# A change to a kernel

A Trainium2 kernel in Tile. Each change is traced through the code before it is run; then its result is given, and at the end why.

## The inputs

From the reference program:

~~~python
D_MODEL = 2048
BATCH = 1
SEQ = 256
DEPTH = 1
CHUNK = 64
D_MIX = D_MODEL
NORM_EPS = 1e-6
DSA_WIDTH = D_MIX // 2
DSA_HEAD_DIM = 128
DSA_HEADS = DSA_WIDTH // DSA_HEAD_DIM
IDX_HEADS = 16
IDX_DIM = 64
TOPK_MAX = 256
ROPE_THETA = 10000.0
RWKV_WIDTH = D_MIX - DSA_WIDTH
RWKV_HEAD_DIM = 64
RWKV_HEADS = RWKV_WIDTH // RWKV_HEAD_DIM
DECAY_LORA = 64
AICL_LORA = 64
GATE_LORA = 160
GN_EPS = 64e-5
N_GROUPS = 4
EXPERTS_PER_GROUP = 4
N_EXPERTS = N_GROUPS * EXPERTS_PER_GROUP
TOP_K_IN_GROUP = 2
D_EXPERT = 512
DSA_SPLITS = (DSA_WIDTH, DSA_WIDTH, DSA_WIDTH, IDX_HEADS * IDX_DIM, IDX_DIM, IDX_HEADS)
RWKV_SPLITS = (RWKV_WIDTH, DECAY_LORA, RWKV_WIDTH, RWKV_WIDTH, AICL_LORA, GATE_LORA)
DSA_COLS = sum(DSA_SPLITS)
RWKV_COLS = sum(RWKV_SPLITS)
IN_COLS = DSA_COLS + RWKV_COLS
A_HEADS = 8
A_EXPAND = 128
A_HEAD_V = 128
A_WIDTH = A_HEADS * A_EXPAND
A_CHUNK = 16
B_GROUPS = ((128, 1), (512, 4), (2048, 16))
B_HEADS_PER_GROUP = 4
B_HEAD_DIM = 64
C_WIDTH = 768
def setup_inputs(seed=0):
    out = dict(first_inputs(seed))
    for name, value in second_inputs(seed + 1).items():
        if name != "x":
            out[name + "_2"] = value
    return out
def setup_inputs(seed=0):
    import zlib
    import numpy as np
    out = dict(_drawn_inputs(seed))
    spreads = {}
    factors = {'q_gain': 7.277,
     'k_gain': 8.0,
     'k_k': 22.336,
     'k_a': 3.0,
     'ln_x_w': 6.824,
     'ln_x_b': 26.91,
     'b_route_group': 8.0,
     'b_route_expert': 29.315,
     'rel_bias_2': 49.662,
     'mix_norm_pre_2': 5.194,
     'mix_norm_post_2': 86.251,
     'b_gate_2': 37.926,
     'hgrn_norm_w_2': 53.989,
     'conv_b_2': 64.0,
     'conv_ln_g_2': 200.0,
     'conv_ln_b_2': 200.0,
     'mlp_norm_pre_2': 21.656,
     'mlp_norm_post_2': 88.651,
     'g_ffn': 4.797}
    for name, (base, spread) in spreads.items():
        noise = np.random.default_rng([zlib.crc32(name.encode()), seed]).standard_normal(out[name].shape)
        drawn = base * np.exp(spread * noise) if base else spread * noise
        out[name] = __import__('jax').numpy.asarray(drawn.astype(out[name].dtype))
    for name, factor in factors.items():
        out[name] = (out[name] * factor).astype(out[name].dtype)
    return out
~~~

## The kernel

This version passes the check below. Parts that the changes do not touch are left out, as marked.

~~~python
import math
from contextlib import ExitStack
import numpy as np
import concourse.bass as bass
import concourse.tile as tile
from concourse import mybir
F32 = mybir.dt.float32
F32R = mybir.dt.float32r
I32 = mybir.dt.int32
AF = mybir.ActivationFunctionType
ALU = mybir.AluOpType
AX = mybir.AxisListType.X
PSUM = bass.MemoryType.PSUM
DRAM = bass.MemoryType.DRAM
P = 128
T = 256
# ... lines 17 to 23 stand in the diff
    out, c = [], 0
# ... lines 25 to 33 left out
class Cat:
    def __init__(self):
        self.at, self.parts, self.n = {}, [], 0
    def add(self, name, a):
        a = np.asarray(a, np.float32)
        a = a.reshape(P, -1)
        self.at[name] = (self.n, a.shape[1])
        self.parts.append(a)
        self.n += a.shape[1]
    def array(self):
        return np.ascontiguousarray(np.concatenate(self.parts, 1))
KT_IN = 2
W_IN_WIDTHS = [384] + [512] * 6 + [512] * 8
def consts_first():
# ... lines 48 to 54 stand in the diff
    incl = same(64) & (s <= t)
    c.add("m_lm", np.stack([strict, incl], 1))
    c.add("m_16", same(16) & (s < t))
    c.add("m_16b", same(16))
    c.add("m_32", same(32) & (s % 32 < 16) & (t % 32 >= 16))
    c.add("m_64", same(64) & (s % 64 < 32) & (t % 64 >= 32))
    c.add("eye16", np.broadcast_to(np.eye(16)[None], (P, 16, 16)))
    scan = (np.arange(512) % 64 != 0)
    c.add("scan", np.broadcast_to(scan[None], (P, 512)))
    tok = np.arange(2)[None, :, None] * P + p[:, None, None]
    for nm, d in (("q", 128), ("i", 64)):
        half = d // 2
        inv = np.float32(10000.0) ** (-np.arange(half, dtype=np.float32) * np.float32(2.0 / d))
# ... lines 68 to 76 stand in the diff
    mu = i["rwkv_shift_mix"].reshape(-1)
# ... lines 78 to 88 left out
def rwkv_order(w):
    dsa, rw = w[:, :4176], w[:, 4176:]
    q, k, v, qi, ki, wi = np.split(dsa, np.cumsum([1024, 1024, 1024, 1024, 64]), axis=1)
# ... lines 92 to 103 left out
class Chunks:
    def __init__(self, tiles):
        self.tiles = tiles
    def __getitem__(self, at):
        p, k, c = at
        return self.tiles[k // 2][p, k % 2, c]
class Kern:
    def __init__(self, ctx, tc, a, cat, par, dbg=None):
# ... lines 112 to 114 left out
        self.cpool = ctx.enter_context(tc.tile_pool(name="cpool", bufs=1))
        self.plin = ctx.enter_context(tc.tile_pool(name="plin", bufs=4, space=PSUM))
        self.pmix = ctx.enter_context(tc.tile_pool(name="pmix", bufs=4, space=PSUM))
        self.dpool = ctx.enter_context(tc.tile_pool(name="dpool", bufs=1, space=DRAM))
# ... lines 119 to 125 stand in the diff
        nc.gpsimd.memset(self.neg01[0:1], 0.0)
    def const_tile(self, name, v, n=1):
        t = self.cpool.tile([P, n], F32, name=name)
        self.nc.gpsimd.memset(t, v)
        return t
    def dump(self, name, ap):
        if name in self.dbg:
            self.nc.sync.dma_start(self.dbg[name], ap)
# ... lines 134 to 136 left out
    def mix(self):
        self.n_mix += 1
        return self.pmix.tile([P, 512], F32, tag="mix", name=f"mix{self.n_mix}")
    def load_cat(self, pool, cat, src, tag, names=None):
# ... lines 141 to 143 left out
    def weights(self, src, off, width, kt, t, name, src_ap=None):
        nc = self.nc
        raw = self.wpool.tile([P, kt, width], F32, tag="raw", bufs=self.raw_bufs, name=f"raw_{name}_{t}")
# ... lines 147 to 165 left out
        ps = [self.lin() for _ in range(nch)]
# ... lines 167 to 176 left out
    def lin_a(self, src, off, width, kt, nk, xT, evac, name, ps=None, k0=0, first=True, last=True):
# ... lines 178 to 201 left out
        nc.vector.tensor_scalar(ms, ss, scale, eps, op0=ALU.mult, op1=ALU.add)
        rs = pool.tile([P, n], F32, tag=name + "rs", name=name + "rs")
# ... lines 204 to 207 left out
        ss = pool.tile([P, 2], F32, tag="nt_ss", name=name + "ss")
# ... lines 209 to 212 left out
        rs = self.rstd(pool, ss, 1.0 / D, 1e-6, 2, "nt")
# ... lines 214 to 235 left out
    def slot(self, shape, name, dtype=F32):
        n = int(np.prod(shape[1:])) * 4
        for size, bufs in self.slots:
            if n <= size:
                return self.mpool.tile(list(shape), dtype, tag=f"s{size}", bufs=bufs, name=name)
# ... lines 241 to 250 stand in the diff
        nc = self.nc
        t = pool.tile([P, T], F32, tag="sh_t", bufs=2, name=name + "t")
        nc.scalar.copy(t, ps[:, T:])
# ... lines 254 to 258 left out
    def head_sums(self, pool, src, name):
        nc = self.nc
        ps = self.mix()
        v = ps[:, :8].rearrange("p (b h) -> p b h", b=2)
        for c in range(2):
            for tb in range(2):
# ... lines 265 to 278 stand in the diff
            fc = c0 + c
            cs = slice(c * P, c * P + P)
            ps = self.mix()
            nc.tensor.matmul(ps[:, :T], lw[:, 0, cs], tdw, start=True, stop=True)
# ... lines 283 to 288 stand in the diff
            cs = slice(c * P, c * P + P)
# ... lines 290 to 295 stand in the diff
        nc.vector.tensor_sub(cx, cum, sw)
        gx, gm, ig = t2("gx"), t2("gm"), t2("ig")
# ... lines 298 to 303 stand in the diff
        for c in range(2):
            sc = pf("k_k")[:, c0 + c:c0 + c + 1]
# ... lines 306 to 311 stand in the diff
        ps = self.mix()
        rnx = t2("rnx", shape=(P, 2, 4, 64))
        nc.gpsimd.tensor_copy(rnx, rn[:, :, :, None].to_broadcast([P, 2, 4, 64]))
        for c in range(2):
# ... lines 316 to 329 stand in the diff
        km, kh = t2("km"), t2("kh")
        for c in range(2):
            fc = c0 + c
            nc.vector.tensor_scalar(km[:, c], a[:, c], pf("k_a")[:, fc:fc + 1], self.omka[:, fc:fc + 1],
# ... lines 334 to 350 stand in the diff
                for tb in range(2):
                    n = (c * 2 + tb) * P
                    nc.tensor.transpose(ps[:, n:n + P], src(c, tb), ident)
# ... lines 354 to 368 stand in the diff
            for tb in range(2):
# ... lines 370 to 388 stand in the diff
        nc.sync.dma_start(cp, sc1.rearrange("u b s t -> (u b) s t"))
        tp = t2("tp", shape=(64, 2, 16, 16))
        nc.vector.tensor_copy(tp[:, 0], cf("eye16").rearrange("p (i m) -> p i m", i=16)[:64])
        tmp = t2("fs", shape=(64, 16, 16))
        for i in range(1, 16):
# ... lines 394 to 399 stand in the diff
        for x in range(2):
            sc2 = self.dpool.tile([8, 8, 16, 16], F32, tag=f"sc2{x}", bufs=2, name=f"sc2_{q}_{x}")
# ... lines 402 to 404 left out
            full = t2(f"T{x}", shape=(P, 8, P))
            nc.vector.tensor_mul(full.rearrange("p u (d t) -> p u d t", t=16),
# ... lines 407 to 415 stand in the diff
                ps = self.mix()
                for j in range(4):
                    u = h * 4 + j
                    nc.tensor.matmul(ps[:, j * P:j * P + P], lhs[:, u], rhs[:, u], start=True, stop=True)
                d = dst[:, h * 4:h * 4 + 4].rearrange("p u t -> p (u t)")
                if add is None:
# ... lines 422 to 448 stand in the diff
            psv = ps.rearrange("p (c b t) -> p c b t", c=2, b=2)
            for c in range(2):
                for tb in range(2):
                    nc.tensor.matmul(psv[:, c, tb], a_tm[:, c, tb], trf[:, (c * 2 + tb) * 2 + i],
# ... lines 453 to 461 stand in the diff
        for n in range(4):
            tb, hb = n // 2, slice((n % 2) * 64, (n % 2) * 64 + 64)
            if n:
                ps = self.mix()
                psv = ps[:, :T].rearrange("p (c i v) -> p c i v", c=2, i=2)
                for c in range(2):
# ... lines 468 to 473 stand in the diff
                for c in range(2):
                    nc.tensor.matmul(psv[:, c], b_tm[hb, c, tb],
                                     uv[hb, c, tb].rearrange("p i v -> p (i v)"), start=True, stop=False)
                    nc.tensor.matmul(psv[:, c], k_tm[hb, c, tb], v_tm[hb, c, tb], start=False, stop=True)
                for i in range(2):
                    hp = slice(i * 64, i * 64 + 64)
                    for c in range(2):
                        gl = gl4[hp, c, n:n + 1]
                        if n == 0:
                            nc.vector.tensor_scalar_mul(st[1][hp, c, i], psv[hp, c, i], gl)
# ... lines 484 to 499 stand in the diff
                        hb = slice(h * 64, h * 64 + 64)
# ... lines 501 to 508 stand in the diff
        mu = t2("mu", shape=(P, 2, 4))
        nc.vector.tensor_reduce(mu, yt, axis=AX, op=ALU.add)
# ... lines 511 to 526 stand in the diff
            nc.vector.tensor_mul(y2[:, tb].rearrange("p (c i) v -> p c i v", c=2), vv, bb)
        nc.vector.tensor_add(yt, yt, y2)
        ps = self.mix()
        psv = ps.rearrange("p (c b t) -> p c b t", c=2, b=2)
# ... lines 531 to 543 stand in the diff
        lora = self.lora
        def ev(c, ps):
            self.shift_evac(pool, ps, pf("mu_lora")[:, c:c + 1], lora[:, c], f"lo{c}")
        self.lin_b(src, 0, 384, KT_IN, xT, ev, "lora")
        tdw = pool.tile([P, T], F32, name="tdw")
        nc.scalar.activation(tdw, lora[:, 0], AF.Tanh)
# ... lines 550 to 565 stand in the diff
            off += D * 512
        return off, Chunks(yT)
    def rope_heads(self, dst, src, tabs, nh, half, tmp):
        nc = self.nc
        x = src.rearrange("p (h d) -> p h d", h=nh)
        y = dst.rearrange("p (h d) -> p h d", h=nh)
        t = tmp.rearrange("p (h d) -> p h d", h=nh)
        x1, x2 = x[:, :, :half], x[:, :, half:]
        bc = lambda v: v[:, None, :].to_broadcast([P, nh, half])
        nc.vector.tensor_mul(y[:, :, :half], x1, bc(tabs[0]))
        nc.vector.tensor_mul(t[:, :, :half], x2, bc(tabs[1]))
        nc.vector.tensor_mul(y[:, :, half:], x2, bc(tabs[2]))
        nc.vector.tensor_mul(t[:, :, half:], x1, bc(tabs[3]))
        nc.vector.tensor_sub(y[:, :, :half], y[:, :, :half], t[:, :, :half])
# ... lines 580 to 592 stand in the diff
        ki = self.slot((P, 2, P), "ki")
        ps = self.mix()
        for tb in range(2):
            nc.tensor.transpose(ps[:, tb * P:tb * P + P], lora[:, 2, tb * P:tb * P + P], ident)
        nc.scalar.copy(ki.rearrange("p b d -> p (b d)"), ps[:, :T])
        wi = pool.tile([P, 2, 16], F32, name="wi")
# ... lines 599 to 601 left out
        for tb in range(2):
# ... lines 603 to 645 stand in the diff
        cs = cf("cosq").rearrange("p (b d) -> p b d", b=2)
        sn = cf("sinq").rearrange("p (b d) -> p b d", b=2)
        tabs = self.slot((P, 2, 4, 64), name + "tab")
        g1 = gt[:, None, :64].to_broadcast([P, 2, 64])
        g2 = gt[:, None, 64:].to_broadcast([P, 2, 64])
        nc.vector.tensor_mul(tabs[:, :, 0], cs, g1)
# ... lines 652 to 676 stand in the diff
            psT = self.mix()
            for tb in range(2):
                n = (tb + 1) * P
                ps = self.mix()
                nc.tensor.matmul(ps[:, :n], qT[h // 4][:, h % 4, tb * P:tb * P + P], kT[h // 4][:, h % 4, :n], start=True, stop=True)
                lg = self.slot((P, T), f"lg{h}_{tb}")
                mx = pool.tile([P, 1], F32, tag="mx", bufs=3, name=f"mx{h}_{tb}")
                nc.vector.scalar_tensor_tensor(lg[:, :n], ps[:, :n], rs[:, tb, h:h + 1], sel[:, tb, :n],
                                               op0=ALU.mult, op1=ALU.add)
                nc.vector.tensor_reduce(mx, lg[:, :n], axis=AX, op=ALU.max, negate=True)
                z = pool.tile([P, 1], F32, tag="z", bufs=3, name=f"z{h}_{tb}")
                nc.scalar.activation(lg[:, :n], lg[:, :n], AF.Exp, bias=mx, accum_out=z)
                nc.vector.reciprocal(z, z)
                nc.vector.tensor_scalar_mul(lg[:, :n], lg[:, :n], z)
                for sb in range(tb + 1):
# ... lines 692 to 699 stand in the diff
            if h % 2 == 0:
                ys.append(self.slot((P, 2, 512), f"yd{h}", F32R))
# ... lines 702 to 708 stand in the diff
        def pair(name, dst):
# ... lines 710 to 735 stand in the diff
# ... lines 736 to 747 left out
        nc.vector.tensor_reduce(mx, v, axis=AX, op=ALU.max)
# ... lines 749 to 753 left out
        nc.vector.tensor_reduce(mw, oh, axis=AX, op=ALU.max)
# ... lines 755 to 757 left out
        nc, cf = self.nc, self.cm
# ... lines 759 to 770 left out
            ss = tp.tile([P, 2], F32, name="ss")
# ... lines 772 to 807 left out
        nc.vector.tensor_reduce(mx, g, axis=AX, op=ALU.max)
        nc.vector.tensor_sub(eg, g, bc4(mx))
        nc.scalar.activation(eg, eg, AF.Exp)
        nc.vector.tensor_reduce(pg, eg, axis=AX, op=ALU.add)
# ... lines 812 to 816 left out
        for tb in range(2):
            nc.vector.tensor_mul(me[:, tb], ev[:, tb], og[:, tb, None, :].to_broadcast([P, 4, 4]))
        le = t("le", 2, 4)
        nc.vector.tensor_reduce(le, me, axis=AX, op=ALU.add)
        mx2 = t("mx2", 2)
        nc.vector.tensor_reduce(mx2, le, axis=AX, op=ALU.max)
        nc.vector.tensor_sub(le, le, bc4(mx2))
        nc.scalar.activation(le, le, AF.Exp)
        o1, v1 = self.first_max(pool, le, w4, 4, "o1")
# ... lines 826 to 834 left out
        sel, gate, s2 = t("sel", 2, 16), t("gate", 2, 16), t("s2", 2, 16)
        gk = lambda x, tb: x[:, tb].rearrange("p (g k) -> p g k", g=4)
        for tb in range(2):
# ... lines 838 to 841 left out
        for tb in range(2):
# ... lines 843 to 847 left out
        ps = self.mix()
# ... lines 849 to 858 left out
        ps = self.mix()
        for tb in range(2):
# ... lines 861 to 875 left out
        ps = self.mix()
# ... lines 877 to 927 left out
        src = self.a["w_e"]
# ... lines 929 to 950 left out
    def experts(self, pool, x, ident, hh, hl, sel, pos, aux):
# ... lines 952 to 955 left out
        src = self.a["w_e"]
# ... lines 957 to 981 left out
        for tb in range(2):
            for cg in range(4):
                cs = slice(cg * 512, cg * 512 + 512)
                yb = pool.tile([P, 2, 512], F32, tag="yb", bufs=2, name=f"yb{tb}{cg}")
# ... lines 986 to 994 stand in the diff
        self.nc.scalar.activation(self.cact, self.pc("c"), AF.Silu)
    def ada_part(self, part, done):
# ... lines 997 to 1019 left out
        src = self.a["b_ada"]
# ... lines 1021 to 1125 left out
        for tb in range(2):
# ... lines 1127 to 1158 left out
        ps = self.mix()
# ... lines 1160 to 1228 left out
        ps = self.mix()
# ... lines 1230 to 1235 left out
        ps = self.mix()
        for tb in range(2):
# ... lines 1238 to 1240 left out
        rs = self.rstd(pool, ps[:, :2], 1.0 / 768, 1e-6, 2, "cvr")
# ... lines 1242 to 1244 left out
        for tb in range(2):
# ... lines 1246 to 1257 left out
    def mixers(self, hT, ya, yb, yc, ident):
        nc, tc = self.nc, self.tc
        src = self.a["w_in_2"]
# ... lines 1261 to 1306 left out
        with ExitStack() as outer:
            pb = outer.enter_context(tc.tile_pool(name="bc", bufs=1, reuse_waits="tile"))
# ... lines 1309 to 1349 left out
        src = self.a["b_gate"]
# ... lines 1351 to 1376 left out
    def resid(self, pool, x, o, ss, gain, name, then=None):
        nc = self.nc
        s2 = pool.tile([P, 2], F32, name=name + "s2")
        nc.vector.tensor_reduce(s2, ss, axis=AX, op=ALU.add)
        rs = self.rstd(pool, s2, 1.0 / D, 1e-6, 2, name)
        for tb in range(2):
# ... lines 1383 to 1409 left out
        for qt in range(4):
# ... lines 1411 to 1495 left out
def second_block(kn, tc, x, out, ident, xspill):
    nc = kn.nc
    with ExitStack() as ctx:
        ada = ctx.enter_context(tc.tile_pool(name="ada", bufs=1, reuse_waits="tile"))
# ... lines 1500 to 1556 left out
def first_mixers(kn, tc, x, ident):
    nc, a = kn.nc, kn.a
    with ExitStack() as ctx:
        cp = ctx.enter_context(tc.tile_pool(name="c1", bufs=1))
        kn.wpool = ctx.enter_context(tc.tile_pool(name="w1", bufs=1))
        kn.raw_bufs, kn.hl_bufs = 4, 2
        kn.cf = kn.load_cat(cp, kn.cat, a["cst1"], "cst1")
        kn.pf = kn.load_cat(cp, kn.par, a["par1"], "par1")
        xs = ExitStack()
        xp = xs.enter_context(tc.tile_pool(name="xp", bufs=1, side="right"))
        xT = xp.tile([P, KC, 512], F32R, name="xT")
        kn.lora = cp.tile([P, 3, T], F32, name="lora")
        with tc.tile_pool(name="nrm1", bufs=1, reuse_waits="tile") as np_:
# ... lines 1570 to 1573 left out
        kn.mpool = mp = ctx.enter_context(tc.tile_pool(name="mx", bufs=1, reuse_waits="tile"))
        kn.slots = SLOTS
# ... lines 1576 to 1578 left out
# ... lines 1579 to 1589 stand in the diff
        if not xs:
            xp = ctx.enter_context(tc.tile_pool(name="res", bufs=1, side="right", reuse_waits="tile"))
            xs.append(xp.tile([P, 2, D], F32, name="x"))
        return xs[0]
    first_mixers(kn, tc, x, ident)
    with ExitStack() as c2:
        cm = c2.enter_context(tc.tile_pool(name="c2", bufs=1, reuse_waits="tile"))
        kn.wpool = c2.enter_context(tc.tile_pool(name="w2", bufs=1, reuse_waits="tile"))
        kn.raw_bufs, kn.hl_bufs = 4, 3
        kn.cm = kn.load_cat(cm, consts_moe(), a["cst2"], "cst2")
        kn.moe(x(), ident)
    with ExitStack() as c3:
        cp = c3.enter_context(tc.tile_pool(name="c3", bufs=1, reuse_waits="tile"))
        kn.wpool = c3.enter_context(tc.tile_pool(name="w3", bufs=1, reuse_waits="tile"))
        kn.raw_bufs, kn.hl_bufs = 4, 2
        kn.cs2 = kn.load_cat(cp, consts_second(), a["cst3"], "cst3")
        kn.pc = kn.load_cat(cp, PAR3, a["par3"], "par3")
        second_block(kn, tc, x(), out, ident, None)
PAR1 = PAR3 = None
def layout(inputs):
# ... lines 1610 to 1619 left out
# ... lines 1620 to 1626 stand in the diff
        cst2=consts_moe().array(), g_ffn=f["g_ffn"],
# ... lines 1628 to 1650 left out
~~~

## The check

Each version is built for the chip and then run in the instruction-level simulator with its race detector on. The run must end, and the outputs must be finite and agree with the reference within bounds. A version can fail by a data race, a semaphore race, a deadlock, NaN or inf, wrong values, a read of memory that it has not written, or a refusal by the build. The simulator fills memory that was never written with NaN and refuses most reads of bytes that still belong to an earlier tile. Tile gives a tile its slot at its first write; tiles of one tag take their slots in the order in which the code first writes them, while other ready work may be reordered; a deadlock over slots is found when the kernel is built. The race detector takes semaphore waits and drains, with what follows from them, as order. Queue order serves between TensorE's matmuls and transposes, except in the row-tile case below; on another engine it does not order a compute instruction's write after an earlier compute instruction's read, whatever the distance. It also counts as data races, when nothing orders them, two engines on one PSUM bank and 32-partition quadrant, reads included; two matmuls from different row tiles of one tiling mode into one bank and quadrant; and two Pool instructions in which different Q7 cores both read or both write the same 16 partitions, the cores being counted from each operand's start partition. A wait on an engine's compute instruction covers its earlier compute instructions. Most reads of SBUF or PSUM bytes last written under another tensor's name are refused, padding included.

## Change 1, to the kernel above

~~~diff
--- before.py
+++ after.py
@@ -17,7 +17,7 @@
 D = 2048
 KC = 16
 NEG = -1.0e30
-SLOTS = ((64, 12), (512, 6), (1024, 8), (2048, 18), (4096, 16))
+SLOTS = ((64, 8), (512, 2), (1024, 3), (2048, 15), (4096, 13))
 KAPPA = math.exp(-0.5)
 def pack_cols(w, widths, kt):
     k = w.shape[0]
@@ -48,7 +48,6 @@
     c = Cat()
     p = np.arange(P)
     s, t = p[:, None], p[None, :]
-    c.add("ident", np.eye(P))
     c.add("bsel", (p[:, None] // 64 == np.arange(2)[None]))
     same = lambda n: (s // n == t // n)
     strict = same(64) & (s < t)
@@ -68,9 +67,10 @@
         ang = tok.astype(np.float32) * inv.astype(np.float32)[None, None, :]
         c.add("cos" + nm, np.cos(ang.astype(np.float64)))
         c.add("sin" + nm, np.sin(ang.astype(np.float64)))
-    key = np.arange(T)[None, None, :]
-    c.add("fill", np.where(key < (tok // 64 + 1) * 64, 0.0, NEG))
     return c
+def fill_const():
+    tok = np.arange(2)[None, :, None] * P + np.arange(P)[:, None, None]
+    return np.where(np.arange(T)[None, None, :] < (tok // 64 + 1) * 64, 0.0, NEG)
 def params_first(i):
     c = Cat()
     c.add("g_mix", cols(i["g_mix"]))
@@ -119,7 +119,8 @@
         self.cat, self.par = cat, par
         self.n_lin = self.n_mix = self.n_t = 0
         self.sub = 1024
-        self.bg = None
+        self.lanes = {n: [] for n in ("rwkv", "dsa", "ada")}
+        self.width = dict(rwkv=2)
         self.half = self.const_tile("half", -0.5, 16)
         self.ones = self.const_tile("ones", 1.0, P)
         self.neg01 = self.const_tile("neg01", -1.0)
@@ -241,10 +242,6 @@
         raise ValueError(name)
     def rwkv_setup(self, pool):
         nc = self.nc
-        self.bbd = pool.tile([P, 2, 2, 2, P], F32, name="bbd")
-        self.kbd = pool.tile([P, 2, 2, 2, P], F32, name="kbd")
-        nc.gpsimd.memset(self.bbd, 0.0)
-        nc.gpsimd.memset(self.kbd, 0.0)
         self.omka = pool.tile([P, 8], F32, name="omka")
         nc.vector.tensor_scalar(self.omka, self.pf("k_a"), -1.0, 1.0, op0=ALU.mult, op1=ALU.add)
     def shift_evac(self, pool, ps, mu, out, name):
@@ -265,14 +262,14 @@
                 nc.tensor.matmul(v[:, tb, 2 * c:2 * c + 2], src[:, c, tb * P:tb * P + P],
                                  self.cf("bsel"), start=True, stop=True)
         return v
-    def rwkv_quarter(self, pool, q, kvr, tdw, sdg, da_rows):
+    def rwkv_quarter(self, pool, q, kvr, tdw, sdg, da_rows, done):
         nc, cf, pf = self.nc, self.cf, self.pf
         k, v, r = kvr
-        ident = cf("ident")
+        ident = self.ident
         c0 = 2 * q
         def t2(tag, shape=(P, 2, T)):
             return self.slot(shape, f"rk{tag}{q}")
-        lw = t2("lw", shape=(P, 4, T))
+        lw = pool.tile([P, 4, T], F32, tag="lw", bufs=1, name=f"lw{q}")
         nc.sync.dma_start(lw, self.a["w_lora"][q])
         sw, a = t2("sw"), t2("a")
         for c in range(2):
@@ -283,6 +280,7 @@
             nc.tensor.matmul(ps[:, T:], lw[:, 1, cs], da_rows, start=True, stop=True)
             nc.scalar.activation(sw[:, c], ps[:, :T], AF.Sigmoid, bias=pf("w0")[:, fc:fc + 1])
             nc.scalar.activation(a[:, c], ps[:, T:], AF.Sigmoid, bias=pf("a0")[:, fc:fc + 1])
+        yield
         g = t2("g")
         ps = self.mix()
         for c in range(2):
@@ -290,6 +288,7 @@
             nc.tensor.matmul(ps[:, c * T:c * T + T], lw[:, 2, cs], sdg[:, 0], start=True, stop=False)
             nc.tensor.matmul(ps[:, c * T:c * T + T], lw[:, 3, cs], sdg[:, 1], start=False, stop=True)
         nc.scalar.copy(g, ps.rearrange("p (c t) -> p c t", c=2))
+        yield
         flat = lambda x: x.rearrange("p c t -> p (c t)")
         cum, cx = t2("cum"), t2("cx")
         nc.vector.tensor_tensor_scan(flat(cum), cf("scan"), flat(sw), 0.0, op0=ALU.mult, op1=ALU.add)
@@ -298,6 +297,7 @@
         nc.scalar.activation(gx, cx, AF.Exp, scale=-KAPPA)
         nc.scalar.activation(gm, cum, AF.Exp, scale=-KAPPA)
         nc.scalar.activation(ig, cum, AF.Exp, scale=KAPPA)
+        yield
         gl4 = t2("gl", shape=(P, 2, 4))
         nc.gpsimd.tensor_copy(gl4, gm.rearrange("p c (n t) -> p c n t", n=4)[:, :, :, 63])
         kkr, sq = t2("kkr"), t2("sq")
@@ -306,6 +306,7 @@
             nc.scalar.activation(kkr[:, c], k[:, c], AF.Copy, scale=sc)
         nc.scalar.activation(sq, kkr, AF.Square)
         hs = self.head_sums(pool, sq, f"kk{q}")
+        yield
         rn = t2("rn", shape=(P, 2, 4))
         nc.vector.tensor_scalar(rn, hs, 1e-24, None, op0=ALU.max)
         nc.gpsimd.tensor_tensor(rn, rn, self.half[:, :8].rearrange("p (b h) -> p b h", b=2), op=ALU.pow)
@@ -316,14 +317,17 @@
             for tb in range(2):
                 nc.tensor.transpose(ps[:, c * T + tb * P:c * T + tb * P + P],
                                     rnx[:, tb, 2 * c:2 * c + 2].rearrange("p h v -> p (h v)"), ident)
+        yield
         kk = t2("kk")
         nc.vector.tensor_mul(kk, kkr, ps.rearrange("p (c t) -> p c t", c=2))
+        yield
         ar = t2("ar", shape=(P, 2, 2, 2, P))
         by_tb = lambda x: x.rearrange("p c (b t) -> p c b t", b=2)
         for c in range(2):
             nc.vector.scalar_tensor_tensor(ar[:, c, :, 0], by_tb(kk)[:, c], -1.0, by_tb(gx)[:, c],
                                            op0=ALU.mult, op1=ALU.mult)
             nc.vector.tensor_mul(ar[:, c, :, 1], by_tb(r)[:, c], by_tb(gm)[:, c])
+        yield
         bh = t2("bh")
         nc.vector.tensor_mul(bh, kk, a)
         nc.vector.tensor_mul(bh, bh, ig)
@@ -334,17 +338,15 @@
                                     op0=ALU.mult, op1=ALU.add)
         nc.vector.tensor_mul(km, km, k)
         nc.vector.tensor_mul(kh, km, ig)
+        yield
         rk = t2("sq")
         for c in range(2):
             nc.vector.scalar_tensor_tensor(rk[:, c], km[:, c], pf("r_k")[:, c0 + c:c0 + c + 1], r[:, c],
                                            op0=ALU.mult, op1=ALU.mult)
         bs = self.head_sums(pool, rk, f"bn{q}")
+        yield
         bon = t2("bon", shape=(P, 2, 4))
         nc.scalar.copy(bon, bs)
-        for i in range(2):
-            hp = slice(i * 64, i * 64 + 64)
-            nc.gpsimd.tensor_copy(self.bbd[hp, :, :, i], by_tb(bh)[hp])
-            nc.gpsimd.tensor_copy(self.kbd[hp, :, :, i], by_tb(kh)[hp])
         def to_tm(src, name):
             ps = self.mix()
             for c in range(2):
@@ -354,15 +356,17 @@
             o = t2(name, shape=(P, 2, 2, P))
             nc.scalar.copy(o.rearrange("p c b f -> p (c b f)"), ps)
             return o
+        yield
         a_tm = to_tm(lambda c, tb: ar[:, c, tb, 0], "atm")
         b_tm = to_tm(lambda c, tb: bh[:, c, tb * P:tb * P + P], "btm")
+        yield
         k_tm = to_tm(lambda c, tb: kh[:, c, tb * P:tb * P + P], "ktm")
         v_tm = to_tm(lambda c, tb: v[:, c, tb * P:tb * P + P], "vtm")
+        yield
         mrb = t2("mrb", shape=(P, 2, 2, 2, P))
-        lm = [t2(f"lm{c}", shape=(P, 2, 2, 2, P)) for c in range(2)]
-        n16 = t2("n16", shape=(P, 2, 2, 2, P))
-        n32 = t2("n32", shape=(P, 2, 2, 2, P))
-        n64 = t2("n64", shape=(P, 2, 2, 2, P))
+        lma = t2("lma", shape=(P, 2, 2, 2, P))
+        lmb = t2("lmb", shape=(P, 2, 2, 2, P))
+        nn = t2("nn", shape=(P, 2, 2, 2, P))
         mb = lambda m: m[:, None, :].to_broadcast([P, 2, P])
         mlm = cf("m_lm").rearrange("p (a t) -> p a t", a=2)
         for c in range(2):
@@ -370,19 +374,38 @@
                 pb = self.mix()
                 pk = self.mix()
                 rhs = ar[:, c, tb].rearrange("p a t -> p (a t)")
-                for i in range(2):
-                    nc.tensor.matmul(pb[:, i * T:i * T + T], self.bbd[:, c, tb, i], rhs, start=True, stop=True)
-                for i in range(2):
-                    nc.tensor.matmul(pk[:, i * T:i * T + T], self.kbd[:, c, tb, i], rhs, start=True, stop=True)
+                for p, h in ((pb, bh), (pk, kh)):
+                    for i in range(2):
+                        hp = slice(i * 64, i * 64 + 64)
+                        nc.tensor.matmul(p[:, i * T:i * T + T], h[hp, c, tb * P:tb * P + P], rhs[hp],
+                                         start=True, stop=True)
                 pbv = pb.rearrange("p (i a t) -> p i a t", i=2, a=2)
-                nc.vector.tensor_mul(n16[:, c, tb], pbv[:, :, 0], mb(cf("m_16")))
-                nc.vector.tensor_mul(n32[:, c, tb], pbv[:, :, 0], mb(cf("m_32")))
-                nc.vector.tensor_mul(n64[:, c, tb], pbv[:, :, 0], mb(cf("m_64")))
+                nc.scalar.copy(nn[:, c, tb], pbv[:, :, 0])
                 nc.vector.tensor_mul(mrb[:, c, tb], pbv[:, :, 1], mb(mlm[:, 1]))
-                nc.vector.tensor_mul(lm[c][:, tb], pk.rearrange("p (i a t) -> p i a t", i=2, a=2),
-                                     mlm[:, None].to_broadcast([P, 2, 2, P]))
+                pkv = pk.rearrange("p (i a t) -> p i a t", i=2, a=2)
+                nc.vector.tensor_mul(lma[:, c, tb], pkv[:, :, 0], mb(mlm[:, 0]))
+                nc.vector.tensor_mul(lmb[:, c, tb], pkv[:, :, 1], mb(mlm[:, 1]))
+                yield
+        def times_v(dst, l):
+            ps = self.mix()
+            for c in range(2):
+                for tb in range(2):
+                    for i in range(2):
+                        u = (c * 2 + tb) * 2 + i
+                        nc.tensor.matmul(ps[:, u * 64:u * 64 + 64], l[:, c, tb, i],
+                                         v_tm[:, c, tb, i * 64:i * 64 + 64], start=True, stop=True)
+            nc.scalar.copy(dst.rearrange("p u v -> p (u v)"), ps)
+        lv = t2("lv", shape=(P, 8, 64))
+        times_v(lv, lma)
+        y0 = t2("y0", shape=(P, 8, 64))
+        times_v(y0, lmb)
+        def masked(n):
+            d = t2(n, shape=(P, 8, P))
+            nc.vector.tensor_mul(d, nn.rearrange("p c b i t -> p (c b i) t"),
+                                 cf(n)[:, None, :].to_broadcast([P, 8, P]))
+            return d
         cc = t2("cc", shape=(P, 8, 16))
-        nc.vector.tensor_reduce(cc, n16.rearrange("p c b i (d t) -> p (c b i) t d", t=16), axis=AX, op=ALU.add)
+        nc.vector.tensor_reduce(cc, masked("m_16").rearrange("p u (d t) -> p u t d", t=16), axis=AX, op=ALU.add)
         sc1 = self.dpool.tile([8, 8, 16, 16], F32, tag="sc1", bufs=2, name=f"sc1_{q}")
         nc.sync.dma_start(sc1.rearrange("u b s t -> (b s) u t"), cc)
         cp = t2("cp", shape=(64, 16, 16))
@@ -394,6 +417,8 @@
             nc.vector.tensor_mul(tmp[:, :i, :i], cp[:, :i, i][:, None].to_broadcast([64, i, i]),
                                  tp[:, 0, :i, :i].rearrange("p j m -> p m j"))
             nc.vector.tensor_reduce(tp[:, 0, i, :i], tmp[:, :i, :i], axis=AX, op=ALU.add)
+            if i % 4 == 3:
+                yield
         nc.vector.tensor_copy(tp[:, 1], tp[:, 0].rearrange("p i m -> p m i"))
         tt = []
         m16b = cf("m_16b").rearrange("p (d t) -> p d t", t=16)
@@ -407,9 +432,8 @@
                                  co[:, :, None, :].to_broadcast([P, 8, 8, 16]),
                                  m16b[:, None].to_broadcast([P, 8, 8, 16]))
             tt.append(full)
+        yield
         tn, tr = tt
-        uflat = lambda x: x.rearrange("p c b i t -> p (c b i) t")
-        n32u, n64u = uflat(n32), uflat(n64)
         z = t2("Z", shape=(P, 8, P))
         def units(dst, lhs, rhs, add=None):
             for h in range(2):
@@ -422,27 +446,25 @@
                     nc.scalar.copy(d, ps)
                 else:
                     nc.vector.tensor_add(d, add[:, h * 4:h * 4 + 4].rearrange("p u t -> p (u t)"), ps)
-        units(z, n32u, tn)
+        units(z, masked("m_32"), tn)
+        yield
         units(tn, tr, z, add=tn)
+        yield
         units(tr, z, tr, add=tr)
+        yield
         z2 = t2("Z", shape=(P, 8, P))
-        units(z2, n64u, tn)
+        units(z2, masked("m_64"), tn)
+        yield
         units(tr, z2, tr, add=tr)
+        yield
         trf = tr
-        lv = t2("lv", shape=(P, 8, 64))
-        ps = self.mix()
-        for c in range(2):
-            for tb in range(2):
-                for i in range(2):
-                    u = (c * 2 + tb) * 2 + i
-                    nc.tensor.matmul(ps[:, u * 64:u * 64 + 64], lm[c][:, tb, i, 0],
-                                     v_tm[:, c, tb, i * 64:i * 64 + 64], start=True, stop=True)
-        nc.scalar.copy(lv.rearrange("p u v -> p (u v)"), ps)
+        yield
         uu = t2("uu", shape=(P, 8, 64))
         ps = self.mix()
         for u in range(8):
             nc.tensor.matmul(ps[:, u * 64:u * 64 + 64], trf[:, u], lv[:, u], start=True, stop=True)
         nc.scalar.copy(uu.rearrange("p u v -> p (u v)"), ps)
+        yield
         at = t2("at", shape=(P, 2, 2, P))
         for i in range(2):
             ps = self.mix()
@@ -453,9 +475,10 @@
                                      start=True, stop=True)
             hp = slice(i * 64, i * 64 + 64)
             nc.scalar.copy(at[hp], psv[hp])
+        yield
         st = [None]
         for n in range(3):
-            s = t2(f"st{n}", shape=(P, 2, 2, 64))
+            s = pool.tile([P, 2, 2, 64], F32, tag=f"st{n}", bufs=1, name=f"st{n}_{q}")
             nc.gpsimd.memset(s, 0.0)
             st.append(s)
         uv = uu.rearrange("p (c b i) v -> p c b i v", c=2, b=2)
@@ -468,6 +491,7 @@
                     nc.tensor.matmul(psv[:, c], at[:, c, tb], st[n][:, c].rearrange("p i v -> p (i v)"),
                                      start=True, stop=True)
                 nc.vector.tensor_add(uv[hb, :, tb], uv[hb, :, tb], psv[hb])
+                yield
             if n < 3:
                 ps = self.mix()
                 psv = ps[:, :T].rearrange("p (c i v) -> p c i v", c=2, i=2)
@@ -484,16 +508,15 @@
                         else:
                             nc.vector.tensor_add(st[n + 1][hp, c, i], st[n][hp, c, i], psv[hp, c, i])
                             nc.vector.tensor_scalar_mul(st[n + 1][hp, c, i], st[n + 1][hp, c, i], gl)
+                yield
         yt = t2("yt", shape=(P, 2, 4, 64))
         ps = self.mix()
         psv = ps.rearrange("p (b c i v) -> p b c i v", b=2, c=2, i=2)
         for tb in range(2):
             for c in range(2):
                 for i in range(2):
-                    nc.tensor.matmul(psv[:, tb, c, i], lm[c][:, tb, i, 1], v_tm[:, c, tb, i * 64:i * 64 + 64],
+                    nc.tensor.matmul(psv[:, tb, c, i], mrb[:, c, tb, i], uv[:, c, tb, i],
                                      start=(tb + c + i == 0), stop=False, skip_group_check=True)
-                    nc.tensor.matmul(psv[:, tb, c, i], mrb[:, c, tb, i], uv[:, c, tb, i], start=False,
-                                     stop=False, skip_group_check=True)
                 for h in range(2):
                     n = tb * 2 + h
                     if n:
@@ -501,8 +524,11 @@
                         nc.tensor.matmul(psv[hb, tb, c].rearrange("p i v -> p (i v)"),
                                          ar[:, c, tb, 1, hb], st[n][:, c].rearrange("p i v -> p (i v)"),
                                          start=False, stop=(tb + c + h == 3), skip_group_check=True)
-        nc.scalar.copy(yt.rearrange("p b h v -> p (b h v)"), ps)
-        lnw = t2("lnw")
+        nc.vector.tensor_add(yt.rearrange("p b (c i) v -> p c b i v", c=2),
+                             y0.rearrange("p (c b i) v -> p c b i v", c=2, b=2),
+                             psv.rearrange("p b c i v -> p c b i v"))
+        yield
+        lnw = pool.tile([P, 2, T], F32, tag="lnw", bufs=1, name=f"lnw{q}")
         src = self.a["ln_x"]
         nc.sync.dma_start(lnw, bass.AP(tensor=src.tensor, offset=src.offset + q * T,
                                        ap=[[0, P], [1024, 2], [1, T]]))
@@ -511,16 +537,19 @@
         nc.vector.tensor_scalar_mul(mu, mu, 1.0 / 64)
         bc = lambda x: x[:, :, :, None].to_broadcast([P, 2, 4, 64])
         nc.vector.tensor_sub(yt, yt, bc(mu))
+        yield
         y2 = t2("y2", shape=(P, 2, 4, 64))
         nc.vector.tensor_mul(y2, yt, yt)
         var = t2("var", shape=(P, 2, 4))
         nc.vector.tensor_reduce(var, y2, axis=AX, op=ALU.add)
         rs = self.rstd(pool, var.rearrange("p b h -> p (b h)"), 1.0 / 64, 64e-5, 8, "rk")
+        yield
         nc.vector.tensor_mul(yt, yt, bc(rs.rearrange("p (b h) -> p b h", b=2)))
         lw = lambda j: lnw[:, j][:, None].to_broadcast([P, 2, T])
         yf = yt.rearrange("p b h v -> p b (h v)")
         nc.vector.tensor_mul(yf, yf, lw(0))
         nc.vector.tensor_add(yf, yf, lw(1))
+        yield
         for tb in range(2):
             vv = v_tm[:, :, tb].rearrange("p c (i v) -> p c i v", i=2)
             bb = bon[:, tb].rearrange("p (c i) -> p c i", c=2)[:, :, :, None].to_broadcast([P, 2, 2, 64])
@@ -531,13 +560,14 @@
         for c in range(2):
             for tb in range(2):
                 nc.tensor.transpose(psv[:, c, tb], yf[:, tb, c * P:c * P + P], ident)
+        yield
         yg = t2("yg")
         nc.vector.tensor_mul(yg, g, ps.rearrange("p (c t) -> p c t", c=2))
         self.dump(f"yg{q}", yg)
         yT = self.slot((P, 2, 512), f"yr{q}", F32R)
         for c in range(2):
             self.split_into(yT, c, yg[:, c])
-        return yT
+        done[q] = yT
     def w_in_rwkv(self, pool, xT):
         nc, pf, cf = self.nc, self.pf, self.cf
         src = self.a["w_in"]
@@ -550,16 +580,16 @@
         sdg = pool.tile([P, 2, T], F32, name="sdg")
         nc.scalar.activation(sdg, lora[:, 1:3], AF.Sigmoid)
         off = D * 384
-        kvr, yT = {}, []
+        kvr, yT = {}, {}
         def ev2(c, ps):
             n = self.g6 * 4 + c
             q, s = divmod(n, 6)
             t, cc = divmod(s, 2)
             if (q, t) not in kvr:
-                kvr[q, t] = self.slot((P, 2, T), f"kvr{q}_{t}")
+                kvr[q, t] = pool.tile([P, 2, T], F32, tag="kvr", bufs=6, name=f"kvr{q}_{t}")
             self.shift_evac(pool, ps, pf("mu_rkv")[:, n:n + 1], kvr[q, t][:, cc], f"s{n}_")
             if s == 5:
-                yT.append(self.rwkv_quarter(pool, q, [kvr[q, j] for j in range(3)], tdw, sdg, lora[:, 0]))
+                self.spawn("rwkv", self.rwkv_quarter(pool, q, [kvr[q, j] for j in range(3)], tdw, sdg, lora[:, 0], yT))
         for g in range(6):
             self.g6 = g
             self.lin_b(src, off, 512, KT_IN, xT, ev2, f"rk{g}")
@@ -580,13 +610,11 @@
         nc.vector.tensor_add(y[:, :, half:], y[:, :, half:], t[:, :, half:])
     def transpose_heads(self, dst, src, tb, ident):
         nc = self.nc
-        for h in range(2):
-            ps = self.mix()
-            for j in range(4):
-                c = h * 4 + j
-                nc.tensor.transpose(ps[:, j * P:j * P + P], src[:, c * P:c * P + P], ident)
-            nc.scalar.copy(dst[h][:, :, tb * P:tb * P + P], ps.rearrange("p (j t) -> p j t", j=4))
-    def dsa_index(self, pool, qi, lora, ident):
+        ps = self.mix()
+        for c in range(4):
+            nc.tensor.transpose(ps[:, c * P:c * P + P], src[:, c * P:c * P + P], ident)
+        nc.scalar.copy(dst[:, :, tb * P:tb * P + P], ps.rearrange("p (j t) -> p j t", j=4))
+    def dsa_index(self, pool, qi, lora, ident, done):
         nc, cf = self.nc, self.cf
         cosi = cf("cosi").rearrange("p (b d) -> p b d", b=2)
         sini = cf("sini").rearrange("p (b d) -> p b d", b=2)
@@ -603,43 +631,49 @@
             tabs = (cosi[:, tb], sini[:, tb], cosi[:, tb], sini[:, tb])
             self.rope_heads(kr[:, tb, 0], ki[:, tb, 32:96], tabs, 1, 32, kt)
         nc.vector.tensor_copy(kr[:, :, 1], kr[:, :, 0])
-        kbd = self.slot((P, 2, T), "ki_bd")
-        nc.gpsimd.memset(kbd, 0.0)
+        kiT = pool.tile([P, T], F32, name="kiT")
         ps = self.mix()
         for tb in range(2):
             nc.tensor.transpose(ps[:, tb * P:tb * P + P], kr[:, tb].rearrange("p i d -> p (i d)"), ident)
-        for i in range(2):
-            hp = slice(i * 64, i * 64 + 64)
-            nc.scalar.copy(kbd[hp, i], ps[hp, :T])
+        nc.scalar.copy(kiT, ps[:, :T])
+        yield
         qiT = [self.slot((P, 4, T), f"qiT{h}") for h in range(2)]
-        for tb in range(2):
-            qr = self.slot((P, 1024), f"qir{tb}")
-            qt = self.slot((P, 1024), f"qit{tb}")
-            tabs = (cosi[:, tb], sini[:, tb], cosi[:, tb], sini[:, tb])
-            self.rope_heads(qr, qi[tb], tabs, 16, 32, qt)
-            self.transpose_heads(qiT, qr, tb, ident)
-        sel = self.slot((P, 2, T), "sel")
-        nc.vector.tensor_copy(sel, cf("fill").rearrange("p (b s) -> p b s", b=2))
+        for g in range(2):
+            for tb in range(2):
+                qr = self.slot((P, 512), f"qir{g}{tb}")
+                qt = self.slot((P, 512), f"qit{g}{tb}")
+                tabs = (cosi[:, tb], sini[:, tb], cosi[:, tb], sini[:, tb])
+                self.rope_heads(qr, qi[g][tb], tabs, 8, 32, qt)
+                yield
+                self.transpose_heads(qiT[g], qr, tb, ident)
+        sel = pool.tile([P, 2, T], F32, name="sel")
+        nc.sync.dma_start(sel, self.a["fill"])
         for tb in range(2):
             n = (tb + 1) * P
             for j in range(8):
                 ps = self.mix()
                 psv = ps.rearrange("p (i s) -> p i s", i=2)[:, :, :n]
-                nc.tensor.matmul(psv, qiT[j // 4][:, j % 4, tb * P:tb * P + P], kbd[:, :, :n], start=True, stop=True)
+                for i in range(2):
+                    hp = slice(i * 64, i * 64 + 64)
+                    nc.tensor.matmul(psv[:, i], qiT[j // 4][hp, j % 4, tb * P:tb * P + P], kiT[hp, :n],
+                                     start=True, stop=True)
                 rl = self.slot((P, 2, T), f"rl{tb}_{j}")
                 nc.scalar.activation(rl[:, :, :n], psv, AF.Relu)
                 for i in range(2):
                     h = 2 * j + i
                     nc.vector.scalar_tensor_tensor(sel[:, tb, :n], rl[:, i, :n], wi[:, tb, h:h + 1],
                                                    sel[:, tb, :n], op0=ALU.mult, op1=ALU.add)
+                yield
             m8 = pool.tile([P, 8], F32, tag="m8", bufs=2, name=f"m8_{tb}")
             for r in range(8):
                 nc.vector.max(out=m8, in_=sel[:, tb, :n])
                 nc.vector.match_replace(out=sel[:, tb, :n], in_to_replace=m8, in_values=sel[:, tb, :n],
                                         imm_value=-3.0e38)
+                if r % 2:
+                    yield
             nc.vector.tensor_scalar(sel[:, tb, :n], sel[:, tb, :n], -2.0e38, NEG, op0=ALU.is_gt, op1=ALU.mult)
-        return sel
-    def dsa_prep(self, pool, raw, gain, is_k, dst, rs, ident, name):
+        done["sel"] = sel
+    def dsa_prep(self, pool, raw, gain, is_k, ident, name, done):
         nc, cf = self.nc, self.cf
         gt = pool.tile([P, P], F32, tag="gain", bufs=2, name=name + "g")
         nc.sync.dma_start(gt, bass.AP(tensor=gain.tensor, offset=gain.offset, ap=[[0, P], [1, P]]))
@@ -652,25 +686,35 @@
         nc.vector.tensor_mul(tabs[:, :, 1], sn, g2)
         nc.vector.tensor_mul(tabs[:, :, 2], cs, g2)
         nc.vector.tensor_mul(tabs[:, :, 3], sn, g1)
+        yield
+        dst = [self.slot((P, 4, T), f"{name}T{h}") for h in range(2)]
+        rs = pool.tile([P, 2, 8], F32, name="rs_" + name)
         ss = pool.tile([P, 2, 8], F32, tag="qss", bufs=2, name=name + "ss")
-        for tb in range(2):
-            sq = self.slot((P, 1024), f"{name}sq{tb}")
-            nc.scalar.activation(sq, raw[tb], AF.Square)
-            nc.vector.tensor_reduce(ss[:, tb], sq.rearrange("p (h d) -> p h d", h=8), axis=AX, op=ALU.add)
+        for g in range(2):
+            for tb in range(2):
+                sq = self.slot((P, 512), f"{name}sq{g}{tb}")
+                nc.scalar.activation(sq, raw[g][tb], AF.Square)
+                nc.vector.tensor_reduce(ss[:, tb, 4 * g:4 * g + 4], sq.rearrange("p (h d) -> p h d", h=4), axis=AX,
+                                        op=ALU.add)
         nc.vector.tensor_scalar(ss, ss, 1.0 / 128, 1e-6, op0=ALU.mult, op1=ALU.add)
         nc.gpsimd.tensor_tensor(rs, ss, self.half[:, :16].rearrange("p (b h) -> p b h", b=2), op=ALU.pow)
-        for tb in range(2):
-            qr = self.slot((P, 1024), f"{name}r{tb}")
-            qt = self.slot((P, 1024), f"{name}t{tb}")
-            tb4 = [tabs[:, tb, j] for j in range(4)]
-            if is_k:
-                x = raw[tb].rearrange("p (h d) -> p h d", h=8)
-                nc.vector.tensor_mul(x, x, rs[:, tb, :, None].to_broadcast([P, 8, P]))
-            self.rope_heads(qr, raw[tb], tb4, 8, 64, qt)
-            self.transpose_heads(dst, qr, tb, ident)
-    def dsa_attend(self, pool, qT, kT, v, sel, rs, ident):
-        nc = self.nc
-        ys = []
+        yield
+        for g in range(2):
+            for tb in range(2):
+                qr = self.slot((P, 512), f"{name}r{g}{tb}")
+                qt = self.slot((P, 512), f"{name}t{g}{tb}")
+                tb4 = [tabs[:, tb, j] for j in range(4)]
+                if is_k:
+                    x = raw[g][tb].rearrange("p (h d) -> p h d", h=4)
+                    nc.vector.tensor_mul(x, x, rs[:, tb, 4 * g:4 * g + 4, None].to_broadcast([P, 4, P]))
+                self.rope_heads(qr, raw[g][tb], tb4, 4, 64, qt)
+                yield
+                self.transpose_heads(dst[g], qr, tb, ident)
+        yield
+        done[name] = dst, rs
+    def dsa_attend(self, pool, v, ident, done):
+        nc = self.nc
+        (qT, rs), (kT, _), sel, ys = done["q"], done["k"], done["sel"], done["y"]
         nc.vector.tensor_scalar_mul(rs, rs, 128.0 ** -0.5)
         for h in range(8):
             pt = self.slot((P, 3, P), f"pt{h}")
@@ -692,8 +736,9 @@
                     d = (tb if sb == 0 else 2) * P
                     nc.tensor.transpose(psT[:, d:d + P], lg[:, sb * P:sb * P + P], ident)
             nc.scalar.copy(pt.rearrange("p a t -> p (a t)"), psT[:, :3 * P])
+            yield
             py = self.mix()
-            vh = lambda sb: v[sb][:, h * P:h * P + P]
+            vh = lambda sb: v[h // 4][sb][:, (h % 4) * P:(h % 4) * P + P]
             nc.tensor.matmul(py[:, :T], vh(0), pt[:, :2].rearrange("p a t -> p (a t)"), start=True, stop=False,
                              skip_group_check=True)
             nc.tensor.matmul(py[:, P:T], vh(1), pt[:, 2], start=False, stop=True, skip_group_check=True)
@@ -702,7 +747,6 @@
             yT = ys[-1][:, h % 2]
             nc.scalar.copy(yT[:, :T], py[:, :T])
             nc.vector.tensor_sub(yT[:, T:], py[:, :T], yT[:, :T].bitcast(F32))
-        return Chunks(ys)
     def w_in_dsa(self, pool, xT, off, ident):
         nc = self.nc
         src = self.a["w_in"]
@@ -710,26 +754,25 @@
             nonlocal off
             for g in range(2):
                 def ev(tb, ps, g=g):
-                    nc.scalar.copy(dst[tb][:, g * 512:g * 512 + 512], ps)
+                    nc.scalar.copy(dst[g][tb], ps)
                 self.lin_a(src, off, 512, KT_IN, KC, xT, ev, f"{name}{g}")
                 off += D * 512
         def raw(n):
-            return [self.slot((P, 1024), f"{n}{tb}") for tb in range(2)]
+            return [[pool.tile([P, 512], F32, tag="raw_tm", bufs=6, name=f"{n}{g}{tb}") for tb in range(2)]
+                    for g in range(2)]
+        done = dict(y=[])
         qi = raw("qi_tm")
         pair("wqi", qi)
-        sel = self.dsa_index(pool, qi, self.lora, ident)
-        self.dump("sel", sel)
-        rs = {}
-        tT = {}
+        self.spawn("dsa", self.dsa_index(pool, qi, self.lora, ident, done))
         for n, g in (("q", "q_gain"), ("k", "k_gain")):
+            self.drain("rwkv")
             x = raw(n + "_tm")
             pair("w" + n, x)
-            rs[n] = pool.tile([P, 2, 8], F32, name="rs_" + n)
-            tT[n] = [self.slot((P, 4, T), f"{n}T{h}") for h in range(2)]
-            self.dsa_prep(pool, x, self.a[g], n == "k", tT[n], rs[n], ident, n)
+            self.spawn("dsa", self.dsa_prep(pool, x, self.a[g], n == "k", ident, n, done))
         v = raw("v_tm")
         pair("wv", v)
-        return self.dsa_attend(pool, tT["q"], tT["k"], v, sel, rs["q"], ident)
+        self.spawn("dsa", self.dsa_attend(pool, v, ident, done))
+        return Chunks(done["y"])
     def w_out(self, x, yd, yr):
         nc = self.nc
         src = self.a["w_out"]
@@ -986,9 +1029,20 @@
                 nc.sync.dma_start(yb, yv[tb, :, :, cs])
                 nc.vector.tensor_add(x[:, tb, cs], x[:, tb, cs], yb[:, 0])
                 nc.vector.tensor_add(x[:, tb, cs], x[:, tb, cs], yb[:, 1])
-    def tick(self):
-        if self.bg is not None:
-            next(self.bg, None)
+    def spawn(self, lane, gen):
+        self.lanes[lane].append(gen)
+    def tick(self, lanes=None):
+        busy = False
+        for n in lanes or self.lanes:
+            q = self.lanes[n]
+            for g in q[:self.width.get(n, 1)]:
+                if next(g, self) is self:
+                    q.remove(g)
+            busy = busy or bool(q)
+        return busy
+    def drain(self, *lanes):
+        while self.tick(lanes):
+            pass
     def ada_setup(self, pool):
         self.adap = pool
         self.cact = self.cpool.tile([P, KC], F32, name="cact")
@@ -1579,11 +1633,12 @@
         xs.close()
         for tb in range(2):
             nc.sync.dma_start(x()[:, tb], a["x"][tb * P:tb * P + P])
+        kn.drain("rwkv", "dsa")
         kn.w_out(x(), yd, yr)
 def program(ctx, tc, a, out):
     nc = tc.nc
     kn = Kern(ctx, tc, a, consts_first(), PAR1)
-    ident = kn.cpool.tile([P, P], F32, name="ident")
+    ident = kn.ident = kn.cpool.tile([P, P], F32, name="ident")
     nc.sync.dma_start(ident, a["ident"])
     xs = []
     def x():
@@ -1620,7 +1675,7 @@
     PAR1, PAR3 = params_first(f), params_second(s)
     oh, ok = rel_consts()
     a = dict(
-        x=f["x"], ident=np.eye(P), cst1=consts_first().array(), par1=PAR1.array(),
+        x=f["x"], ident=np.eye(P), cst1=consts_first().array(), fill=fill_const(), par1=PAR1.array(),
         w_in=pack_cols(rwkv_order(f["w_in"]), W_IN_WIDTHS, KT_IN), w_lora=lora_pack(f),
         ln_x=np.stack([f["ln_x_w"], f["ln_x_b"]]), q_gain=f["q_gain"], k_gain=f["k_gain"],
         w_out=pack_cols(np.concatenate([f["w_out"][1024:], f["w_out"][:1024]]), [512] * 4, KT_IN),
~~~

### Trace

1. Hunks, in order.
 - `SLOTS` shrinks: 64 B 12→8, 512 B 6→2, 1024 B 8→3, 2048 B 18→15, 4096 B 16→13.
 - `consts_first` drops `ident` and `fill`. `fill_const` feeds a new DRAM input `fill`, and `self.ident` replaces `cf("ident")`.
 - `self.bg` becomes `self.lanes`, with `width` 2 for rwkv.
 - `rwkv_setup` loses `bbd` and `kbd` and their memsets.
 - `rwkv_quarter` becomes a generator. `lw`, `lnw` and `st0..2` move to `pool` with `bufs=1`, and `kvr` moves with `bufs=6`.
 - The pb/pk matmuls take `h[hp]` and `rhs[hp]` instead of zero-padded operands.
 - `n16`, `n32`, `n64` become `nn` plus `masked`; `lm` splits into `lma` and `lmb`; `lv` and `y0` are computed early.
 - `y0` is added after the yt accumulation.
 - DSA: `kiT` replaces `kbd`, `sel` is loaded by DMA, raw tiles are 512 wide with `bufs=6`, and index, prep and attend are generators.

2. Space. Removing `bbd` and `kbd` frees 2 × 4096 B. The slots lose 4·32 (the tiles in the 64 B class are 32 B) + 4·512 + 5·1024 + 3·2048 + 3·4096 = 25,728 B. New tiles: `lw` 4096, `lnw` 2048, `st` 3 × 1024, `kvr` 6 × 2048, `raw_tm` 6 × 2048, `kiT` 1024, `sel` 2048, in all 36,864 B. The constants lose 512 + 2048 B. The net is 36,864 − 8192 − 25,728 − 2560 = 384 B. Growth is small and the total cannot be formed from the printed lines.

3. `ident` and `fill`. `nc.sync.dma_start(ident, a["ident"])` writes `kn.ident` before `first_mixers`. `sel` `[P,2,T]` gets its 512 columns from `nc.sync.dma_start(sel, self.a["fill"])`, and `fill_const()` has shape `(128,2,256)` with the old formula. Every byte is written before the `scalar_tensor_tensor` reads it. The Python `p` is rebound to a PSUM tile in the inner loop of `rwkv_quarter`, but no later line there uses it as an index.

4. The pb/pk matmuls, first trip, c=0, tb=0. `rhs` is `ar[:,0,0]`, 256 columns.
 - i=0: `h[0:64, 0, 0:128]` and `rhs[0:64]`, K=64, start partition 0, output `pb[:, 0:256]` on partitions 0–127.
 - i=1: `h[64:128, 0, 0:128]` and `rhs[64:128]`, K=64, start partition 64, output `pb[:, 256:512]` on partitions 0–127.
 Values: the old operand `bbd[hp,:,:,i]` was zero outside `hp`, so a 128-row contraction equalled this 64-row one. The arithmetic is the same.

5. Can those two matmuls overlap in one bank? The Trainium skill's TensorE page states that the row tile follows from the start partition of `lhsT` and `rhs`, and that matmuls on distinct row groups run concurrently. Here i=0 is row tile 0 and i=1 is row tile 64 of the same 64-row mode. `pb` is `[P, 512]` F32, exactly one 2 KiB bank. Both outputs span all four quadrants of that bank, in different columns. The skill's PSUM page says different row tiles cannot access one bank at the same time, that software must order them, and that such writes raised a collision at four or more fp32 columns; here there are 256.

6. Does anything order them? Both are TensorE instructions into one tile. Tile gives two TensorE instructions queue order only, and queue order does not serve across row tiles. No read or copy stands between i=0 and i=1; `nc.scalar.copy(nn...)` comes only after both. Their operands are ready before either starts. The suspicion stands: the pair is unordered. The same happens in `pk`, on a middle trip (c=0, tb=1) and on the last (c=1, tb=1), in every quarter. Disjoint columns do not rescue it.

7. Was this shape already in use? The state update uses `b_tm[hb...]` and `k_tm[hb...]`, but one value of n gives one `hb` for the whole `ps`, so a single row tile writes that bank. The yt matmul with `ar[:, c, tb, 1, hb]` contracts all 128 rows and slices the output, which is a column tile. `psv[hb]` after full-K matmuls is likewise safe from this. Two row tiles in one bank are therefore new.

8. `dsa_index`. `psv[:, i]` comes from `qiT[...][hp, ...]` and `kiT[hp, :n]`. With tb=0, j=0: i=0 writes columns 0–127 from row tile 0 and i=1 columns 256–383 from row tile 64, on all quadrants of one bank. This is the same fault, 16 times.

9. `times_v` and yt. `lma[:, c, tb, i]` has K=128, and eight outputs of 64 columns fill one bank from the full row tile. In yt, `start=(tb + c + i == 0)` still opens with the first matmul of the bank, so later columns find clear bits and overwrite. The former `lm` term now arrives through `y0`, laid out (c b i) and permuted to (c b i v) views on all three operands. The shapes agree at P,2,2,2,64, and only one input is in PSUM.

10. `masked`. `nn` holds the unmasked product. `masked("m_16")` and the others multiply by the same masks. The reduce over d in `p u t d` matches the old order. The values close.

11. Slots and generators. Between yields a quarter near Z holds `ar`, `mrb`, `nn`, `tn`, `tr` and `z`, six 4096 B slots, and seven while a mask tile lives; two quarters plus kept `yr` tiles could exceed 13 without stagger. `st` with `bufs=1`, `kvr` with 6 and `raw_tm` with 6 against 8 (q and k) likewise depend on how often `tick` is called inside `lin_a` and `lin_b`. Those lines are left out, so a slot deadlock is possible but not shown.

12. `tick` and ada. `next(g, self) is self` detects exhaustion, and iterating a slice makes `q.remove(g)` safe. Where ada generators are started is left out. `kn.drain("rwkv", "dsa")` fills `yT` and `done["y"]` before `w_out` reads them. The generators do not use the closed `xp` pool.

13. Weighing. The row-tile conflict in pb/pk occurs on every schedule and is met in the first rwkv quarter; `dsa_index` repeats it. A slot deadlock at build would come earlier, but rests on unseen tick counts. The forecast is a data race on the PSUM bank of `pb`, between the i=0 and i=1 matmuls.

Verdict before the run: it fails with a data race (chance of passing: 5 in 100).

### Result

The version failed with a data race.

~~~text
PsumBankConflict: PSUM bank conflict (core 0): PE WRITE(mix23_1234) and the earlier PE WRITE(mix23_1234) both use PSUM bank 6, partitions 0-31, and nothing orders them: the earlier instruction is PE instruction #628 and engine PE is only synchronized with PE instructions through #604. PSUM collision: two Tensor Engine matmuls from different row tiles (stationary operands at SBUF partitions 0 and 64, tiling mode 64x128) write the same PSUM bank quadrant (partitions 0-127 and 0-127) without ordering. The PE array runs different row tiles of one tiling mode concurrently; on trn2 this is NRT error 1004 (PSUM_COLLISION) at 4 or more fp32 columns per matmul and silently wrong sums at 1-2 columns.
Prior Instruction I-1236 :  PE Matmult out=[dt.float32@mix23_1234_set:[[512, 128], [1, 256]]] in=[dt.float32@rkar0_969_set:[[1024, 64], [1, 256]], dt.float32@rkbh0_996_set:[[512, 64], [1, 128]]] start_tensor_calc=True stop_tensor_calc=True tile_size=(64, 128) tile_position=(0, 0) 
Current Instruction I-1237 :  PE Matmult out=[dt.float32@mix23_1234_set+256:[[512, 128], [1, 256]]] in=[dt.float32@rkar0_969_set+65536:[[1024, 64], [1, 256]], dt.float32@rkbh0_996_set+32768:[[512, 64], [1, 128]]] start_tensor_calc=True stop_tensor_calc=True tile_size=(64, 128) tile_position=(64, 0)  update:S[PE_49]+=2
~~~

## Trying a fix

Steps 5 and 6 found this fault: `mix23_1234` is `pb`; I-1236 and I-1237 read `rkar0` and `rkbh0` at partitions 0 and 64, tiling mode 64x128, into bank 6. Step 8's `dsa_index` repeats it. Each row tile needs its own PSUM tile.

~~~diff
--- before.py
+++ after.py
@@ -372,18 +372,16 @@
         for c in range(2):
             for tb in range(2):
-                pb = self.mix()
-                pk = self.mix()
                 rhs = ar[:, c, tb].rearrange("p a t -> p (a t)")
-                for p, h in ((pb, bh), (pk, kh)):
-                    for i in range(2):
-                        hp = slice(i * 64, i * 64 + 64)
-                        nc.tensor.matmul(p[:, i * T:i * T + T], h[hp, c, tb * P:tb * P + P], rhs[hp],
+                for i in range(2):
+                    hp = slice(i * 64, i * 64 + 64)
+                    ps = self.mix()
+                    for j, h in enumerate((bh, kh)):
+                        nc.tensor.matmul(ps[:, j * T:j * T + T], h[hp, c, tb * P:tb * P + P], rhs[hp],
                                          start=True, stop=True)
-                pbv = pb.rearrange("p (i a t) -> p i a t", i=2, a=2)
-                nc.scalar.copy(nn[:, c, tb], pbv[:, :, 0])
-                nc.vector.tensor_mul(mrb[:, c, tb], pbv[:, :, 1], mb(mlm[:, 1]))
-                pkv = pk.rearrange("p (i a t) -> p i a t", i=2, a=2)
-                nc.vector.tensor_mul(lma[:, c, tb], pkv[:, :, 0], mb(mlm[:, 0]))
-                nc.vector.tensor_mul(lmb[:, c, tb], pkv[:, :, 1], mb(mlm[:, 1]))
+                    psv = ps.rearrange("p (j a t) -> p j a t", j=2, a=2)
+                    nc.scalar.copy(nn[:, c, tb, i], psv[:, 0, 0])
+                    nc.vector.tensor_mul(mrb[:, c, tb, i], psv[:, 0, 1], mlm[:, 1])
+                    nc.vector.tensor_mul(lma[:, c, tb, i], psv[:, 1, 0], mlm[:, 0])
+                    nc.vector.tensor_mul(lmb[:, c, tb, i], psv[:, 1, 1], mlm[:, 1])
                 yield
         def times_v(dst, l):
@@ -652,12 +650,11 @@
             n = (tb + 1) * P
             for j in range(8):
-                ps = self.mix()
-                psv = ps.rearrange("p (i s) -> p i s", i=2)[:, :, :n]
+                rl = self.slot((P, 2, T), f"rl{tb}_{j}")
                 for i in range(2):
                     hp = slice(i * 64, i * 64 + 64)
-                    nc.tensor.matmul(psv[:, i], qiT[j // 4][hp, j % 4, tb * P:tb * P + P], kiT[hp, :n],
+                    ps = self.mix()
+                    nc.tensor.matmul(ps[:, :n], qiT[j // 4][hp, j % 4, tb * P:tb * P + P], kiT[hp, :n],
                                      start=True, stop=True)
-                rl = self.slot((P, 2, T), f"rl{tb}_{j}")
-                nc.scalar.activation(rl[:, :, :n], psv, AF.Relu)
+                    nc.scalar.activation(rl[:, i, :n], ps[:, :n], AF.Relu)
                 for i in range(2):
                     h = 2 * j + i
~~~

Each bank now takes one row tile: `bh` and `kh` products of one `i` share it, and a later owner waits for the evacuations. The quarter still takes two mix tiles per trip; `dsa_index` takes two instead of one, each read before the next is requested. SBUF is unchanged. The failing version was already built, so a slot deadlock is less likely; a fault later in the run may still show. Chance of passing: 80 in 100.

The patched version passed the check.

The passing run confirms that no row-tile pair in one bank was flagged any more. The patch cures the fault: no mix tile in either hunk receives two row tiles. The `dsa_index` hunk was not tested alone. The patch gives up the joint evacuations: four become eight per (c, tb) trip, one Relu becomes two per `j`, and `mb` stays behind unused.

## Why change 1 failed

The rule stands on the Trainium skill's PSUM page: different row tiles may not access one bank at the same time, and software must order them. Disjoint columns do not help. Before the change `self.bbd` and `self.kbd`, zero-padded to 128 rows, protected these products: each used one full-height row tile. `dsa_index` had the same protection from its padded `kbd`.

A chip would be harmed: 256 columns is above four, so error 1004. No chip run is shown.

The trace in hindsight. The forecast was right. Steps 4 to 6 decided it, down to the exact pair. Step 8 found the second site, and its count of 16 is right (2 `tb` × 8 `j`); the patched version gives each of those 32 matmuls its own mix tile.

Step 2's sum recounts to 384 B. Step 11 rested on left-out tick calls. The slot counts of the pools, `raw_tm` and `st` included, are the same in the patched version, so its pass settles the doubt about a deadlock at build for that version. The failing version also got past the build, since the simulator reported on it.

To carry over. When matmul operands become partition slices, so that matmuls run on different row tiles of one tiling mode, check that no two of them from different row tiles write one PSUM bank and 32-partition quadrant with only TensorE queue order between them; disjoint columns do not protect them. A separate PSUM tile for each row tile is one way to keep this.
